# A change to a kernel

A Trainium2 kernel in raw Bass. Each change is traced through the code before it is run; then its result is given, and at the end why.

## The inputs

From the reference program:

~~~python
D_MODEL = 1024
BATCH = 1
SEQ = 256
DEPTH = 2
N_HEADS = 8
HEAD_DIM = 64
QK_WIDTH = 2 * N_HEADS * HEAD_DIM
V_WIDTH = N_HEADS * 2 * HEAD_DIM
Q_BLOCK = 128
ATTN_SCALE = HEAD_DIM ** -0.5
CONV_WIDTH = 31
D_FF = 3584
N_EXPERTS = 8
TOP_K = 2
PLE_DIM = 256
N_EVEN = (DEPTH + 1) // 2
N_ODD = DEPTH // 2
NORM_EPS = 1e-6
LN_EPS = 1e-5
kernel_name = 'hybrid_diffattn_conformer_moe_ple'
~~~

The reference program's inputs, by name, type and shape:

~~~text
x: float32 [1, 256, 1024]
p: float32 [2, 1, 256, 256]
mix_norm_g: float32 [2, 1024]
ffn_norm_g: float32 [2, 1024]
attn_w_qkv: float32 [1, 1024, 3072]
attn_w_o: float32 [1, 1024, 1024]
attn_g_q: float32 [1, 2, 64]
attn_g_k: float32 [1, 2, 64]
attn_lam_q1: float32 [1, 64]
attn_lam_k1: float32 [1, 64]
attn_lam_q2: float32 [1, 64]
attn_lam_k2: float32 [1, 64]
attn_g_sub: float32 [1, 128]
conv_w_pw1: float32 [1, 1024, 2048]
conv_b_pw1: float32 [1, 2048]
conv_w_dw: float32 [1, 31, 1024]
conv_b_dw: float32 [1, 1024]
conv_ln_g: float32 [1, 1024]
conv_ln_b: float32 [1, 1024]
conv_w_pw2: float32 [1, 1024, 1024]
conv_b_pw2: float32 [1, 1024]
ffn_w_gate: float32 [1, 1024, 3584]
ffn_w_up: float32 [1, 1024, 3584]
ffn_w_down: float32 [1, 3584, 1024]
moe_w_router: float32 [1, 1024, 8]
moe_b_router: float32 [1, 8]
moe_w_gate: float32 [1, 8, 1024, 3584]
moe_w_up: float32 [1, 8, 1024, 3584]
moe_w_down: float32 [1, 8, 3584, 1024]
ple_w_proj: float32 [2, 256, 1024]
ple_norm_g: float32 [2, 1024]
ple_gate_norm_g: float32 [2, 1024]
ple_w_gate: float32 [2, 1024, 1024]
~~~

## The kernel

This version passes the check below. Parts that the changes do not touch are left out, as marked.

~~~python
from contextlib import ExitStack
import concourse.bass as bass
from concourse import mybir
F32 = mybir.dt.float32
F32R = mybir.dt.float32r
I32 = mybir.dt.int32
ACT = mybir.ActivationFunctionType
ALU = mybir.AluOpType
AX = mybir.AxisListType.X
P = 128
CW = 512
UNIT = 2 * CW
N_CONSTS = 12
N_LATE = 6
PE_BLOCKS = [0, 1, 2, 3]
DVE_BLOCKS = [4, 5, 6, 7]
RING = 14
SPLIT = 4
def program(nc, x, p, mix_norm_g, ffn_norm_g, attn_w_qkv, attn_w_o, attn_g_q, attn_g_k,
# ... lines 20 to 24 left out
    _, S, D = x.shape
    T = S // P
    KT = D // P
    FF = ffn_w_gate.shape[2]
    STEPS = FF // CW
    NE = moe_w_router.shape[2]
    H = attn_w_o.shape[1] // P
    HD = P // 2
# ... lines 33 to 39 stand in the diff
    assert (T, KT, STEPS, NE, H, NQKV, NO) == (2, 8, 7, 8, 8, 6, 2) and 3 * STEPS * 2 % RING == 0
    EPS, LN_EPS = 1e-6, 1e-5
    NEG = -1e30
    U_QKV = 0
    U_WO = U_QKV + 4 * NQKV
    U_FFN = U_WO + 4 * NO
    JOB = 3 * STEPS * 4
    U_PROJ0 = U_FFN + JOB - 4
    U_GATE0 = U_FFN + JOB + 2
    U_PW1 = U_GATE0 + 4 * NO
    U_PW2 = U_PW1 + 16
    U_MOE = U_PW2 + 4 * NO
# ... lines 52 to 57 left out
    with ExitStack() as ctx:
        def sb(name, shape, dt=F32, to=ctx):
            return to.enter_context(nc.sbuf_tensor(name, shape, dt))
        def sem(name):
            return ctx.enter_context(nc.semaphore(name))
# ... lines 63 to 65 left out
        xres = sb("residual", [P, T, D])
        ident = sb("identity", [P, P])
        iota = sb("iota", [P, P])
# ... lines 69 to 77 left out
        jpos = sb("job_positions", [P, T, NCOL])
        jgate = sb("job_gates", [P, T, NCOL])
        jtab = sb("job_table", [1, 16], I32)
        def overlay(*specs):
            with ExitStack() as phase:
                return [sb(name, shape, dt, phase) for name, shape, dt in specs]
        hhi, = overlay(("h_rows_hi", [P, T, D], F32R))
        xn = sb("normed", [P, T, D])
        ahi, alo = overlay(("act_hi", [P, KT, S], F32R), ("act_lo", [P, KT, S], F32R))
        prob, amix, amixT, ident_r, mask_r = overlay(("prob", [P, 3, 2, 3 * P], F32), ("mixed_prob", [P, 2, 3 * P], F32),
                                    ("mixed_prob_T", [P, 2, 3 * P], F32),
                                    ("identity_r", [P, P], F32R), ("mask_r", [P, P], F32R))
        xehi, xelo, hlo = overlay(("job_act_hi", [P, KT, P], F32R), ("job_act_lo", [P, KT, P], F32R),
                                  ("h_rows_lo", [P, T, D], F32R))
        sb("act_region", [P, 2 * KT * S])
        v_sb, qT, kT, lamv = overlay(("values", [P, T, D], F32), ("q_T", [P, H, S], F32),
                                     ("k_T", [P, H, S], F32), ("lambda_vectors", [P, 4, HD], F32))
        sg, hid, hThi, hTlo, ysb, sel, selg, selT = overlay(
            ("silu_gate", [P, T, CW], F32), ("hidden", [P, T, CW], F32),
# ... lines 97 to 102 stand in the diff
        emb, _, sgm, gbc, pThi, pTlo = overlay(
            ("embedding", [P, T, D], F32), ("beside_hidden_T", [P, D], F32), ("gate_sigmoid", [P, T, CW], F32),
            ("norm_row", [P, D], F32), ("p_T_hi", [P, 2, S], F32R), ("p_T_lo", [P, 2, S], F32R))
        _, pnat = overlay(("before_p_rows", [P, 5 * D], F32), ("p_rows", [P, T, 2 * P], F32))
        sb("stage_region", [P, KT * (TAPS - 1 + S) + 2 * KT * S])
        NDIAG = 8
        def diag(n):
            at = CW + n % 4 * P
            return xn[:, n % NDIAG // 4, at:at + P]
        ps = ctx.enter_context(nc.psum_tensor("psum", [P, 8, CW], F32))
# ... lines 113 to 127 left out
        piece_in = [sem(f"piece_in{i}") for i in range(RING)]
        hi_done = sem("hi_done")
        lo_done = sem("lo_done")
        unit_used = sem("unit_used")
# ... lines 132 to 174 left out
        silu_done = sem("silu_done")
        h_done = sem("h_done")
        hT_ready = sem("hT_ready")
        hThi_done = sem("hThi_done")
        hTlo_done = sem("hTlo_done")
# ... lines 180 to 204 left out
        log_ready = sem("logits_ready")
        r_step = sem("router_exp")
        rm_done = sem("route_mask_done")
        cnt_ready = sem("counts_ready")
        tab_done = sem("job_table_done")
        hf_done = sem("h_rows_done")
        hhi_done = sem("h_rows_hi_done")
# ... lines 212 to 217 stand in the diff
        selT_done = sem("one_hot_T_done")
        y_done = sem("y_done")
        sc_ready = sem("scatter_ready")
        sc_done = sem("scatter_added")
        dve_seq = sem("dve_seq")
        act_seq = sem("act_seq")
        out_ready = sem("out_ready")
        stored = sem("stored")
# ... lines 226 to 233 stand in the diff
            def to(self, n):
                while self.next < n:
                    self.one(self.next, self.j)
                    self.next += 1
        class Order:
            def __init__(self, eng, s):
                self.eng, self.s, self.n = eng, s, 0
            def add(self, ins):
                ins.then_inc(self.s, 1)
                self.n += 1
                return self.n
            def wait(self, n):
                self.eng.wait_ge(self.s, n)
            def step(self, ins):
                self.wait(self.add(ins))
        def raw(u):
            return ring[:, (u // 2) % RING, (u % 2) * UNIT:(u % 2 + 1) * UNIT]
        block = ctx.enter_context(nc.Block())
        @block.sync
        def _(sp):
            def load(piece, src, j, kt=4):
                slot = piece % RING
                if piece >= RING:
                    sp.wait_ge(lo_done, after(2 * (piece - RING) + 2, JOB, j))
                dst = ring[:, slot, :].rearrange("p (t n) -> p t n", t=kt)
                sp.dma_start(dst, src).then_inc(piece_in[slot], 16)
# ... lines 260 to 263 left out
            def feed_forward(first, wg, wu, wd, j=None, proj=None):
                def rows(at, s):
# ... lines 266 to 268 left out
                at = first
# ... lines 270 to 281 left out
            for t in range(T):
                sp.dma_start(xres[:, t, :], x[0, t * P:(t + 1) * P, :]).then_inc(x_in, 16)
            tap_rows = conv_w_dw[0].rearrange("k (c n) -> (k c) n", n=P)
            for i in range(2):
                sp.dma_start(stage_t[i], tap_rows[i * TAPROWS:(i + 1) * TAPROWS, :]).then_inc(consts_in, 16)
            sp.wait_ge(consts_in, 16 * N_CONSTS)
# ... lines 288 to 291 left out
            feed_forward(U_FFN // 2, ffn_w_gate[0], ffn_w_up[0], ffn_w_down[0],
                         proj=ple_w_proj[0])
            for c in range(NO):
                columns((U_GATE0 + 4 * c) // 2, ple_w_gate[0], c)
            for i, c in enumerate((0, 2, 1, 3)):
                columns((U_PW1 + 4 * i) // 2, wpw1, c)
            for c in range(NO):
# ... lines 299 to 305 stand in the diff
                                           for w in (moe_w_gate, moe_w_up, moe_w_down)), j)
            load(U_PROJ1 // 2, ple_w_proj[1].rearrange("(t p) n -> p t n", p=P), jobs, 2)
            for c in range(NO):
                columns((U_GATE1 + 4 * c) // 2, ple_w_gate[1], c, jobs)
            for c in range(NO):
                for t in range(T):
                    sp.wait_ge(out_ready, T * c + t + 1)
                    sp.dma_start(out[0, t * P:(t + 1) * P, c * CW:(c + 1) * CW],
                                 xres[:, t, c * CW:(c + 1) * CW]).then_inc(stored, 16)
            sp.wait_ge(stored, 16 * NO * T)
        @block.gpsimd
        def _(pool):
            pool.memset(ident[:, :], 0.0).then_inc(pool_seq, 1)
# ... lines 319 to 329 left out
            for i, src in enumerate((attn_lam_q1, attn_lam_k1, attn_lam_q2, attn_lam_k2)):
                pool.dma_start(lamv[:, i, :], src.broadcast_to([P, HD])).then_inc(late_in, 16)
            pool.dma_start(wr[:, :, :], moe_w_router[0].rearrange("(t p) e -> p t e", p=P)).then_inc(late_in, 16)
            pool.dma_start(rbias[:, :], moe_b_router.broadcast_to([P, NE])).then_inc(late_in, 16)
            def embedding_inputs(i):
                pool.dma_start(pnat[:, :, :], p[i, 0].rearrange("(t p) d -> p t d", p=P)).then_inc(p_in, 16)
                pool.dma_start(gbc[:, :], ple_norm_g[i:i + 1, :].broadcast_to([P, D])).then_inc(p_in, 16)
# ... lines 337 to 339 left out
            pool.dma_start(cT[:, 0:4, 0:2 * P], conv_b_pw2[0:1, :].rearrange("a (c n) -> a c n", c=4)
                           .broadcast_to([P, 4, 2 * P])).then_inc(b_in, 16)
            pool.wait_ge(alo_done, 24)
            pool.dma_start(ysb[:, :], ffn_norm_g[1:2, :].broadcast_to([P, D])).then_inc(g_in, 16)
# ... lines 344 to 346 left out
        def _(pe):
            def wait_unit(u, j):
                pe.wait_ge(lo_done, after(u + 1, JOB, j))
# ... lines 350 to 353 left out
            def linear_unit(u, i, banks, tiles, j=None, ah=ahi, al=alo):
                wait_unit(u, j)
                s = u % SPLIT
                for k in range(2):
                    kt = 2 * i + k
                    cols = slice(k * CW, (k + 1) * CW)
                    for t in range(tiles):
                        rows = slice(t * P, (t + 1) * P)
                        last = three(ps[:, banks + t, :], ah[:, kt, rows], al[:, kt, rows],
                                     whi[:, s, cols], wlo[:, s, cols], kt == 0, kt == KT - 1)
                last.then_inc(unit_used, 1)
            def transpose_half(src, half, banks=4):
                for b in range(2):
                    bank = banks + 2 * half + b
                    for k in range(2):
                        for t in range(T):
                            kt = 4 * half + 2 * b + k
                            at = k * S + t * P
                            last = pe.transpose(ps[:, bank, at:at + P], src[:, t, kt * P:(kt + 1) * P],
                                                ident[:, :])
                    last.then_inc(tp_ready, 1)
# ... lines 375 to 387 left out
            def hidden_transpose(n, tiles, j):
                pe.wait_ge(h_done, after(n, STEPS, j))
                for t in range(tiles):
                    for k in range(4):
                        last = pe.transpose(ps[:, 2 // (3 - tiles) + t, k * P:(k + 1) * P],
                                            hid[:, t, k * P:(k + 1) * P], ident[:, :])
                last.then_inc(hT_ready, 1)
            def down(u, n, s, tiles, j, side=lambda place: None):
                pe.wait_ge(hTlo_done, after(n, STEPS, j))
                for i in range(4):
                    half = i // 2
                    wait_unit(u + i, j)
                    for k in range(2):
                        kt = 2 * (i % 2) + k
                        cols = slice(k * CW, (k + 1) * CW)
# ... lines 403 to 515 left out
            def p_project(u, j, i):
                pe.wait_ge(pTlo_done, i + 1)
                for k in range(2):
                    wait_unit(u + k, j)
                    s = (u + k) % SPLIT
                    for t in range(T):
                        if j is None and k == 0 and t == 1:
                            pe.wait_ge(hTlo_done, STEPS)
                        for half in range(2):
                            rows, cols = slice(t * P, (t + 1) * P), slice(half * CW, (half + 1) * CW)
                            last = three(ps[:, 2 * t + half, :], pThi[:, k, rows], pTlo[:, k, rows],
# ... lines 527 to 549 left out
            for c in range(4):
                pe.wait_ge(chunk_free, C_PW1 + c - 1)
                for i in range(4):
# ... lines 553 to 556 left out
                    for k in range(2):
                        kt = 2 * i + k
                        for b in range(4):
                            cols = slice(k * CW + b * P, k * CW + (b + 1) * P)
                            bank, at = 2 * (c % 2) + b // 2, (b % 2) * S
                            last = three(ps[:, bank, at:at + S], whi[:, u % SPLIT, cols],
                                         wlo[:, u % SPLIT, cols], ahi[:, kt, :], alo[:, kt, :],
                                         kt == 0 and b % 2 == 0, kt == KT - 1, skip_group_check=True)
                    last.then_inc(unit_used, 1)
                    if c == 0 and i == 1:
                        x_transpose(3, 1)
                if c == 0:
                    pe.wait_ge(rdiag_done, 1)
                    for t in range(T):
                        last = pe.matmul(ps[:, 4, t * P:(t + 1) * P], ones[:, :],
                                         xn[:, 0, S + t * P:S + (t + 1) * P], start=True, stop=True)
                    last.then_inc(rbc_ready, 1)
# ... lines 574 to 582 left out
            for n, ch in enumerate(PE_BLOCKS + DVE_BLOCKS):
# ... lines 584 to 587 left out
                last = pe.matmul(ps[:, 0, 0:S], ones[:, :], cy[:, ch, :], start=n == 0, stop=n == KT - 1)
            last.then_inc(mean_ready, 1)
            for b in range(KT):
                pe.wait_ge(csq_done, b // 4 + 1)
                last = pe.matmul(ps[:, 3, 0:S], ones[:, :], csq[:, b, :], start=b == 0, stop=b == KT - 1)
            last.then_inc(var_ready, 1)
            linear(U_PW2, C_PW2, NO, 5, update=4)
            x_transpose(4, 1)
            for t in range(T):
                rows = slice(t * P, (t + 1) * P)
                for kt in range(KT):
                    pe.wait_ge(alo_done, 24 + kt // 2 + 1)
                    for a in (ahi, alo):
                        last = pe.matmul(ps[:, 0, 2 * t * NE:2 * (t + 1) * NE], a[:, kt, rows], wr2[:, kt, :],
                                         start=kt == 0 and a is ahi, stop=kt == KT - 1 and a is alo)
            last.then_inc(log_ready, 1)
# ... lines 604 to 611 left out
            def gather(bank):
                for k in range(4):
                    kt = 4 * (bank - 2) + k
                    cols = slice(kt * P, (kt + 1) * P)
                    for t in range(T):
                        pe.matmul(ps[:, bank, k * P:(k + 1) * P], hhi[:, t, cols], sel[:, t, :],
                                  start=t == 0, stop=False)
                        last = pe.matmul(ps[:, bank, k * P:(k + 1) * P], hlo[:, t, cols], sel[:, t, :],
                                         start=False, stop=t == T - 1)
                last.then_inc(xe_ready, 1)
            pe.wait_ge(hlo_done, T)
            pe.wait_ge(sel_done, 1)
# ... lines 624 to 636 stand in the diff
                        gather(2)
                    if place == STEPS + 1:
                        gather(3)
                    if place == STEPS + 4:
                        scatter(0)
                def scatter(half):
# ... lines 643 to 649 stand in the diff
                feed_forward(U_MOE, STEPS, 1, j, side, xehi, xelo)
                scatter(1)
            pe.wait_ge(hf_done, 2 * T)
            pe.wait_ge(xelo_done, 2 * small_jobs + 2)
            for half in range(2):
                transpose_half(xn, half, 0)
            pe.wait_ge(alo_done, 4 * 7 + 4)
            with pe.If(small_jobs < jobs):
# ... lines 658 to 664 stand in the diff
            x_transpose(5, 1)
            p_project(U_PROJ1, jobs, 1)
            gate(U_GATE1, 8, jobs, lambda c: None)
        @block.scalar
        def _(act):
            def split_hi(u, j):
                act.wait_ge(piece_in[(u // 2) % RING],
                            after(16 * (u // 2 // RING + 1), 16 * (JOB // 2 // RING), j))
                if u >= SPLIT:
                    act.wait_ge(unit_used, after(u - SPLIT + 1, JOB, j))
                act.activation(whi[:, u % SPLIT, :], raw(u), ACT.Copy).then_inc(hi_done, 1)
            split = Splitter(split_hi)
            own = Order(act, act_seq)
            rows = [(V_MIX, mix_norm_g, 16), (V_FFN, ffn_norm_g, 16), (V_PLEG, ple_gate_norm_g, 16),
# ... lines 679 to 683 left out
            for at, src in ((V_GQ, attn_g_q), (V_GK, attn_g_k)):
                act.dma_start(kT[at:at + 1, 0, 0:P], src.rearrange("l c n -> l (c n)")).then_inc(consts_in, 16)
            act.dma_start(kT[V_GSUB:V_GSUB + 1, 0, 0:P], attn_g_sub).then_inc(consts_in, 16)
            def square_half(r, half):
                act.wait_ge(x_half, 2 * (r - 1) + half + 1)
                cols = slice(half * CW, (half + 1) * CW)
                act.activation(xn[:, 0, cols], xres[:, 0, cols], ACT.Square,
                               accum_out=ssq[:, 2 * half:2 * half + 1]).then_inc(ssq_a, 1)
            def root(r):
                act.wait_ge(sum_done, r)
                act.activation(std, ssum, ACT.Sqrt, bias=eps, scale=1.0 / D).then_inc(std_done, 1)
            def hi_half(tp, half, gain, banks=4):
                for b in range(2):
                    act.wait_ge(tp_ready, tp + 2 * half + b + 1)
                    for k in range(2):
                        kt = 4 * half + 2 * b + k
                        ins = act.activation(ahi[:, kt, :], ps[:, banks + 2 * half + b, k * S:(k + 1) * S],
                                             ACT.Copy, scale=gain(kt))
                    ins.then_inc(ahi_done, 1)
# ... lines 703 to 705 left out
            act.activation(xn[:, 0, :], xres[:, 0, :], ACT.Square, accum_out=ssum[:, 0:1]).then_inc(first_a, 1)
            act.wait_ge(first_a, 1)
            act.wait_ge(first_d, 1)
            act.activation(std, ssum, ACT.Sqrt, bias=eps, scale=1.0 / D).then_inc(first_std, 1)
# ... lines 710 to 712 left out
            def qk_transposed(c):
                act.wait_ge(qkT_ready, c + 1)
                dst, gain = (qT, V_GQ) if c < 2 else (kT, V_GK)
                for t in range(T):
                    ins = act.activation(dst[:, 4 * (c % 2):4 * (c % 2) + 4, t * P:(t + 1) * P],
                                         ps[:, 4 + t, :].rearrange("p (h n) -> p h n", h=4), ACT.Copy,
                                         scale=vecs[:, gain:gain + 1])
                ins.then_inc(qkT_done, 1)
            for c in range(NQKV):
                q = U_QKV + 4 * c + 3
                pair = ps[:, 2 * (c % 2):2 * (c % 2) + 2, :]
                if c < 4:
                    split.to(q + 4)
                    act.wait_ge(unit_used, q + 1)
                    if c:
                        act.wait_ge(qk_ssq, c)
                    act.activation(xn[:, :, CW:D], pair, ACT.Square).then_inc(qk_sq, 1)
# ... lines 730 to 733 left out
                else:
                    split.to(q + 4)
                    act.wait_ge(unit_used, q + 1)
                    act.activation(v_sb[:, :, (c - 4) * CW:(c - 3) * CW], pair, ACT.Copy).then_inc(v_done, 1)
            act.activation(ident_r[:, :], ident[:, :], ACT.Copy)
            act.activation(mask_r[:, :], mask[:, :], ACT.Copy).then_inc(mask_r_done, 1)
            act.wait_ge(late_in, 16 * N_LATE)
            act.activation(wr2[:, :, 0:NE], wr[:, :, :], ACT.Copy).then_inc(wr_done, 1)
            act.wait_ge(lam_part, 1)
            act.activation(lamexp, lamsum, ACT.Exp).then_inc(lam_part, 1)
            def exps(h):
# ... lines 745 to 747 left out
                for t in range(T):
                    for c in range(2):
                        i = 4 * (h % 3) + 2 * t + c
                        keys = slice(0, P) if t == 0 else slice(P, 3 * P)
                        ins = act.activation(prob[:, h % 3, c, keys], ps[:, 2 * (h % 2) + c, keys], ACT.Exp,
# ... lines 753 to 819 left out
            def embed_root(i, u_proj, j):
                act.wait_ge(unit_used, after(u_proj + 2, JOB, j))
                for t in range(T):
                    ins = act.activation(emb[:, t, :], ps[:, 2 * t:2 * t + 2, :].rearrange("p b n -> p (b n)"),
# ... lines 824 to 861 left out
            act.activation(xn[:, 1, S:2 * S], ps[:, 4, 0:S], ACT.Copy).then_inc(rbc_done, 1)
            def sigmoids(cc):
                act.wait_ge(glu_in, cc + 1)
                for b in range(4):
                    ch = 4 * cc + b
                    ins = act.activation(csq[:, b, :], csq[:, b, :], ACT.Sigmoid,
                                         bias=vecs[:, V_BPW1 + KT + ch:V_BPW1 + KT + ch + 1])
                ins.then_inc(glu_sig, 1)
            def diagonals(first, n):
                for m in range(first, n):
# ... lines 872 to 874 left out
                    at = k * KT + PE_BLOCKS[i]
                    act.activation(diag(m), ident[:, :], ACT.Copy, scale=taps[:, at:at + 1]).then_inc(diag_done, 1)
# ... lines 877 to 893 left out
            act.activation(xn[:, 0, 0:S], ps[:, 0, 0:S], ACT.Copy, scale=1.0 / D).then_inc(mean_done, 1)
# ... lines 895 to 898 left out
            act.wait_ge(var_ready, 1)
            act.activation(xn[:, 0, CW:CW + S], ps[:, 3, 0:S], ACT.Sqrt, bias=lneps,
                           scale=1.0 / D).then_inc(cstd_done, 1)
            for b in range(KT):
                act.wait_ge(cn_done, b // 2 + 1)
                act.activation(csq[:, b, :], cy[:, b, :], ACT.Silu, bias=vecs[:, V_LNB + b:V_LNB + b + 1],
                               scale=vecs[:, V_LNG + b:V_LNG + b + 1]).then_inc(cs_done, 1)
# ... lines 906 to 916 stand in the diff
            for t in range(T):
                act.wait_ge(hf_done, t + 1)
                act.activation(hhi[:, t, :], hrow[:, t, :], ACT.Copy).then_inc(hhi_done, 1)
            act.wait_ge(r_step, 1)
            act.activation(small[:, 140:142], small[:, 138:140], ACT.Exp).then_inc(r_step, 1)
            def gather_hi(n, j):
                for b in range(2):
                    act.wait_ge(xe_ready, after(n + b + 1, 2, j))
# ... lines 925 to 935 stand in the diff
                        act.wait_ge(selT_ready, j + 1)
                        act.activation(selT[:, :], ps[:, 3, 0:S], ACT.Copy).then_inc(selT_done, 1)
                split.j, split.next = j, U_MOE + 4
                u = feed_forward(U_MOE, STEPS, 1, j, side)
                gather_hi(2, j)
                for half in range(2):
                    split.to(u + 6 + half)
                    act.wait_ge(unit_used, after(u + 2 * half + 2, JOB, j))
                    act.activation(ysb[:, half * CW:(half + 1) * CW], ps[:, 4 + 2 * half, :],
                                   ACT.Copy).then_inc(y_done, 1)
# ... lines 946 to 955 left out
            act.activation(pThi[:, :, :], ps[:, 0, :].rearrange("p (k n) -> p k n", k=2),
                           ACT.Copy).then_inc(pThi_done, 1)
# ... lines 958 to 969 left out
        def _(dve):
            def split_lo(u, j):
                dve.wait_ge(hi_done, after(u + 1, JOB, j))
                dve.tensor_tensor(wlo[:, u % SPLIT, :], raw(u), whi[:, u % SPLIT, :].bitcast(F32),
                                  ALU.subtract).then_inc(lo_done, 1)
            split = Splitter(split_lo)
            own = Order(dve, dve_seq)
            def square_half(r, half):
                cols = slice(half * CW, (half + 1) * CW)
# ... lines 979 to 988 left out
            def lo_half(m, half, gain, banks=4):
                for b in range(2):
                    dve.wait_ge(ahi_done, 4 * m + 2 * half + b + 1)
                    for k in range(2):
                        kt = 4 * half + 2 * b + k
                        src = ps[:, banks + 2 * half + b, k * S:(k + 1) * S]
                        if gain is None:
                            ins = dve.tensor_tensor(alo[:, kt, :], src, ahi[:, kt, :].bitcast(F32), ALU.subtract)
                        else:
                            ins = dve.scalar_tensor_tensor(alo[:, kt, :], src, gain(kt),
                                                           ahi[:, kt, :].bitcast(F32), ALU.mult, ALU.subtract)
                    ins.then_inc(alo_done, 1)
            def add_half(half, q, banks, r):
                dve.wait_ge(unit_used, q + 1)
                cols = xres[:, :, half * CW:(half + 1) * CW]
                dve.tensor_tensor(cols, cols, ps[:, banks:banks + 2, :], ALU.add).then_inc(x_half, 1)
# ... lines 1005 to 1211 left out
            own.wait(n)
            dve.sem_inc(rdiag_done, 1)
            own.step(dve.memset(cT[:, :, 0:TAPS - 1], 0.0))
            def glu_scale(cc):
                dve.wait_ge(unit_used, U_PW1 + 8 * cc + 8)
# ... lines 1217 to 1222 left out
                dve.sem_inc(chunk_free, 2)
            def glu(cc):
# ... lines 1225 to 1230 left out
                own.wait(n)
                dve.sem_inc(glu_done, 1)
# ... lines 1233 to 1241 left out
            for k in range(TAPS):
                for ch in DVE_BLOCKS:
# ... lines 1244 to 1248 left out
                    own.wait(last_of[ch])
                    ins = dve.scalar_tensor_tensor(cy[:, ch, :], src, w, cy[:, ch, :], ALU.mult, ALU.add)
                    if k < TAPS - 1:
                        last_of[ch] = own.add(ins)
                    else:
                        ins.then_inc(conv_done, 1)
            dve.wait_ge(mean_done, 1)
            for b in range(2):
                dve.tensor_tensor(cy[:, 4 * b:4 * b + 4, :], cy[:, 4 * b:4 * b + 4, :],
                                  xn[:, 0:1, 0:S].broadcast_to([P, 4, S]), ALU.subtract).then_inc(cent_done, 1)
            dve.wait_ge(cstd_done, 1)
            own.step(dve.reciprocal(xn[:, 1, 0:S], xn[:, 0, CW:CW + S]))
            for b in range(4):
                dve.tensor_tensor(cy[:, 2 * b:2 * b + 2, :], cy[:, 2 * b:2 * b + 2, :],
                                  xn[:, 1:2, 0:S].broadcast_to([P, 2, S]), ALU.mult).then_inc(cn_done, 1)
            for b in range(4):
                dve.wait_ge(ahi_done, 20 + b + 1)
                dve.tensor_tensor(alo[:, 2 * b:2 * b + 2, :], csq[:, 2 * b:2 * b + 2, :],
                                  ahi[:, 2 * b:2 * b + 2, :].bitcast(F32), ALU.subtract).then_inc(alo_done, 1)
            dve.wait_ge(b_in, 16)
            for t in range(T):
                row4 = xres[:, t, :].rearrange("p (a n) -> p a n", a=4)
                n = own.add(dve.tensor_tensor(row4, row4, cT[:, 0:4, 0:2 * P], ALU.add))
            own.wait(n)
            q = U_PW2 + 3
            split.to(q + 4)
            add_half(0, q, 0, 4)
# ... lines 1276 to 1284 stand in the diff
            lo_half(6, 1, vec(V_FFN + KT))
            root(4)
            dve.wait_ge(g_in, 16)
            for t in range(T):
                dve.scalar_tensor_tensor(hrow[:, t, :], xres[:, t, :], rstd[:, t:t + 1], ysb[:, :],
                                         ALU.mult, ALU.mult).then_inc(hf_done, 1)
            m12, g12 = small[:, 128:132], small[:, 132:136]
            pick = small[:, 112:128].rearrange("p (t e) -> p t e", t=T)
            tmp = selT[:, :].rearrange("p (i n) -> p i n", n=16)
            e3 = lambda i: tmp[:, i, :].rearrange("p (t e) -> p t e", t=T)
            back, oh1, oh2, cand, l2 = e3(0), e3(1), e3(2), e3(3), e3(4)
# ... lines 1296 to 1299 left out
            for part in range(2):
                for t in range(T):
                    at = (2 * t + part) * NE
# ... lines 1303 to 1305 left out
                own.wait(n)
# ... lines 1307 to 1316 left out
            dve.sem_inc(rm_done, 1)
            dve.tensor_tensor(small[:, 138:140], m12[:, 2:4], m12[:, 0:2], ALU.subtract).then_inc(r_step, 1)
            for t in range(T):
                dve.wait_ge(hhi_done, t + 1)
                dve.tensor_tensor(hlo[:, t, :], hrow[:, t, :], hhi[:, t, :].bitcast(F32),
                                  ALU.subtract).then_inc(hlo_done, 1)
# ... lines 1323 to 1326 left out
            own.step(dve.tensor_tensor(oh1, oh1, row(g12[:, 0:2]), ALU.mult))
            own.step(dve.tensor_tensor(oh2, oh2, row(g12[:, 2:4]), ALU.mult))
            pos8, gate8 = e3(10), e3(11)
            own.step(dve.tensor_tensor(gate8, oh1, oh2, ALU.add))
            FAR = 10000.0
            dve.wait_ge(cnt_ready, 1)
            own.step(dve.tensor_scalar(pos8, ps[:, 1, 0:2 * NE].rearrange("p (t e) -> p t e", t=T), FAR, None, ALU.add))
            own.step(dve.tensor_tensor(pos8, pos8, pick, ALU.mult))
            own.step(dve.tensor_scalar(pos8, pos8, -FAR, None, ALU.add))
            dve.tensor_copy(jgate[:, :, 0:1], gate8[:, :, 0:1])
# ... lines 1337 to 1377 stand in the diff
            for i, (v, _) in enumerate(rows_of):
                n = own.add(dve.tensor_tensor(grid(1 + i), hot, by_expert(v), ALU.mult))
            own.wait(n)
# ... lines 1381 to 1392 stand in the diff
                for b in range(2):
                    dve.wait_ge(xehi_done, after(n + b + 1, 2, j))
                    dve.tensor_tensor(xelo[:, 4 * b:4 * b + 4, :],
                                      ps[:, 2 + b, :].rearrange("p (k n) -> p k n", k=4),
# ... lines 1397 to 1405 stand in the diff
                        one_hot(bass.ds(j + 1, 1))
                split.j, split.next = j, U_MOE + 4
                u = feed_forward(U_MOE, STEPS, 1, j, side)
                gather_lo(2, j)
                for k in range(4):
                    half, t = k // 2, k % 2
                    if k != 1:
                        split.to(u + (6, 6, 7, 8)[k])
                    dve.wait_ge(sc_ready, 4 * j + k + 1)
                    cols = xres[:, t, half * CW:(half + 1) * CW]
                    dve.tensor_tensor(cols, cols, ps[:, 5 + 2 * t, :], ALU.add).then_inc(sc_done, 1)
            dve.wait_ge(xe_ready, 2 * small_jobs + 2)
# ... lines 1418 to 1423 left out
            with dve.If(small_jobs < jobs):
                with dve.Fori(small_jobs, jobs) as j:
                    split.j, split.next = j, U_MOE + 4
                    u = feed_forward(U_MOE, STEPS, T, j, lambda place, u: None)
                    for half in range(2):
                        split.to(u + 2 * half + 5)
                        dve.wait_ge(unit_used, after(u + 2 * half + 2, JOB, j))
                        for t in range(T):
                            cols = xres[:, t, half * CW:(half + 1) * CW]
                            dve.scalar_tensor_tensor(cols, ps[:, 4 + 2 * half + t, :], jgate[:, t, bass.ds(j, 1)],
# ... lines 1434 to 1440 stand in the diff
                              pThi[:, :, :].bitcast(F32), ALU.subtract).then_inc(pTlo_done, 1)
            for half in range(2):
                lo_half(8, half, vec(V_PLEG + KT))
            for half in range(2):
                square_half(5, half)
            split.to(U_GATE1 + 4)
            root(5)
# ... lines 1448 to 1471 left out
~~~

## The check

Each version is built for the chip and then run in the instruction-level simulator with its race detector on. The run must end, and the outputs must be finite and agree with the reference within bounds. A version can fail by a data race, a semaphore race, a deadlock, NaN or inf, wrong values, a read of memory that it has not written, or a refusal by the build. The simulator fills memory that was never written with NaN and refuses most reads of bytes that still belong to an earlier tile.

## Change 1, to the kernel above

~~~diff
--- before.py
+++ after.py
@@ -33,7 +33,8 @@
     TAPS = conv_w_dw.shape[1]
     NQKV = attn_w_qkv.shape[2] // CW
     NO = D // CW
-    MAXFULL = (2 * S) // (P + 1)
+    LIGHT = P // 2
+    HW = CW // 2
     MAXJOBS = NE + 1
     NCOL = MAXJOBS + 1
     LAM0 = 0.2
@@ -97,6 +98,10 @@
             ("hidden_T_hi", [P, T, CW], F32R), ("hidden_T_lo", [P, T, CW], F32R),
             ("expert_out", [P, D], F32), ("one_hot", [P, T, P], F32R),
             ("one_hot_gated", [P, T, P], F32), ("one_hot_gated_T", [P, S], F32))
+        _, hTf, _, lanes = overlay(("before_hidden_T", [P, 2 * T * CW], F32), ("hidden_T", [P, 2, P], F32),
+                                   ("between", [P, 2 * T * CW - 2 * P + D + 2 * T * P + S], F32),
+                                   ("paired_lanes", [P, P], F32))
+        xe = sg[:, 1, :].rearrange("p (k n) -> p k n", k=KT)
         hrow, = overlay(("h_rows", [P, T, D], F32))
         cT, cy, csq = overlay(("conv_in_T", [P, KT, TAPS - 1 + S], F32), ("conv_out_T", [P, KT, S], F32),
                               ("conv_square", [P, KT, S], F32))
@@ -212,6 +217,8 @@
         hlo_done = sem("h_rows_lo_done")
         sel_done = sem("one_hot_done")
         xe_ready = sem("gather_ready")
+        xe_done = sem("gather_done")
+        selg_done = sem("one_hot_gated_done")
         xehi_done = sem("gather_hi_done")
         xelo_done = sem("gather_lo_done")
         selT_ready = sem("one_hot_T_ready")
@@ -226,8 +233,9 @@
         def after(n, per, j):
             return n if j is None else j * per + n
         def job_counts(eng):
-            return (eng.snap(eng.value_load(jtab[0:1, NCOL:NCOL + 1], min_val=NE - MAXFULL, max_val=NE + 1)),
-                    eng.snap(eng.value_load(jtab[0:1, NCOL + 1:NCOL + 2], min_val=NE, max_val=MAXJOBS)))
+            return (eng.snap(eng.value_load(jtab[0:1, NCOL:NCOL + 1], min_val=1, max_val=NE)),
+                    eng.snap(eng.value_load(jtab[0:1, NCOL + 1:NCOL + 2], min_val=2, max_val=MAXJOBS - 1)),
+                    eng.snap(eng.value_load(jtab[0:1, NCOL + 2:NCOL + 3], min_val=NE, max_val=MAXJOBS)))
         class Splitter:
             def __init__(self, one):
                 self.next, self.one, self.j = 0, one, None
@@ -299,7 +307,7 @@
                 columns((U_PW2 + 4 * c) // 2, wpw2, c)
             feed_forward(U_MOE // 2, moe_w_gate[0, 0], moe_w_up[0, 0], moe_w_down[0, 0])
             sp.wait_ge(tab_done, 1)
-            _, jobs = job_counts(sp)
+            _, _, jobs = job_counts(sp)
             with sp.Fori(1, jobs) as j:
                 e = sp.snap(sp.value_load(jtab[0:1, bass.ds(j, 1)], min_val=0, max_val=NE - 1))
                 feed_forward(U_MOE // 2, *(w[0, bass.ds(e, 1), :, :].rearrange("a k n -> (a k) n")
@@ -624,13 +632,79 @@
             gather(2)
             gather(3)
             pe.wait_ge(tab_done, 1)
-            small_jobs, jobs = job_counts(pe)
-            with pe.Fori(0, small_jobs) as j:
+            light_jobs, small_jobs, jobs = job_counts(pe)
+            def select_transpose(j):
+                pe.wait_ge(selg_done, j + 1)
+                for t in range(T):
+                    last = pe.transpose(ps[:, 3, t * P:(t + 1) * P], selg[:, t, :], ident[:, :])
+                last.then_inc(selT_ready, 1)
+            with pe.Fori(0, light_jobs) as j:
+                def light_unit(u, lhs, bank, first, last):
+                    slot = (u // 2) % RING
+                    pe.wait_ge(piece_in[slot], after(16 * (u // 2 // RING + 1), 16 * (JOB // 2 // RING), j))
+                    for k in range(2):
+                        for half in range(2):
+                            rows = slice(half * LIGHT, (half + 1) * LIGHT)
+                            cols = slice(k * CW + half * HW, k * CW + (half + 1) * HW)
+                            ins = pe.matmul(ps[rows, bank, 0:HW], lhs(k, half), raw(u)[:, cols],
+                                            start=first and k == 0, stop=last and k == 1)
+                    ins.then_inc(lo_done, 1)
+                def light_linear(u, bank, i):
+                    light_unit(u + i, lambda k, half: xe[:, 2 * i + k, :], bank, i == 0, i == 3)
+                def light_transpose(n):
+                    pe.wait_ge(h_done, after(n, STEPS, j))
+                    for f in range(2):
+                        last = pe.transpose(ps[:, 1, f * P:(f + 1) * P], hid[:, 0, f * P:(f + 1) * P], ident[:, :])
+                    last.then_inc(hT_ready, 1)
+                def light_down(u, n, s):
+                    pe.wait_ge(hThi_done, after(n, STEPS, j))
+                    for i in range(4):
+                        tile_half = i % 2
+                        light_unit(u + i, lambda k, half: hTf[:, k, tile_half * LIGHT:(tile_half + 1) * LIGHT],
+                                   4 + 2 * (i // 2), s == 0 and i % 2 == 0, s == STEPS - 1 and i % 2 == 1)
+                pe.sem_inc(unit_used, JOB)
+                pe.wait_ge(xe_done, 2 * j + 2)
+                pe.wait_ge(xelo_done, 2 * j + 2)
+                u = U_MOE
+                for s in range(STEPS):
+                    n = STEPS + s
+                    pe.wait_ge(silu_done, after(n, STEPS, j))
+                    for i in range(4):
+                        light_linear(u, 0, i)
+                        if i == 1 and s:
+                            light_transpose(n)
+                    u += 4
+                    if s:
+                        if s == 1:
+                            pe.wait_ge(sc_done, 4 * j + 4)
+                        light_down(u, n, s - 1)
+                        u += 4
+                    else:
+                        pe.wait_ge(hThi_done, after(n, STEPS, j))
+                        pe.wait_ge(hTlo_done, after(n, STEPS, j))
+                    if s == 2:
+                        select_transpose(j)
+                    for i in range(4):
+                        light_linear(u, 1, i)
+                    u += 4
+                pe.wait_ge(selT_done, j + 1)
+                pe.wait_ge(sel_done, j + 2)
+                gather(2)
+                light_transpose(2 * STEPS)
+                gather(3)
+                light_down(u, 2 * STEPS, STEPS - 1)
+                pe.wait_ge(y_done, 2 * j + 2)
+                for t in range(T):
+                    for half in range(2):
+                        rows = slice(half * LIGHT, (half + 1) * LIGHT)
+                        pe.matmul(ps[:, (5, 7, 6, 4)[2 * t + half], :], selT[rows, t * P:(t + 1) * P],
+                                  ysb[rows, 0:CW], start=True, stop=True).then_inc(sc_ready, 1)
+            with pe.Fori(light_jobs, small_jobs) as j:
                 def side(place):
+                    if place == 0:
+                        pe.wait_ge(sc_done, 4 * j + 4)
                     if place == 2:
-                        for t in range(T):
-                            last = pe.transpose(ps[:, 3, t * P:(t + 1) * P], selg[:, t, :], ident[:, :])
-                        last.then_inc(selT_ready, 1)
+                        select_transpose(j)
                     if place == STEPS:
                         pe.wait_ge(selT_done, j + 1)
                         pe.wait_ge(sel_done, j + 2)
@@ -643,7 +717,7 @@
                     pe.wait_ge(y_done, 2 * j + (half + 1))
                     for t in range(T):
                         if half:
-                            pe.wait_ge(sc_done, 4 * j + (t + 1))
+                            pe.wait_ge(sc_done, 4 * j + (t + 5))
                         pe.matmul(ps[:, 5 + 2 * t, :], selT[:, t * P:(t + 1) * P],
                                   ysb[:, half * CW:(half + 1) * CW], start=True, stop=True).then_inc(sc_ready, 1)
                 pe.wait_ge(xelo_done, 2 * j + 2)
@@ -658,7 +732,7 @@
                 with pe.Fori(small_jobs, jobs) as j:
                     def full_side(place):
                         if place == 0:
-                            pe.wait_ge(sc_done, 4 * j)
+                            pe.wait_ge(sc_done, 4 * j + 4)
                     feed_forward(U_MOE, STEPS, T, j, full_side)
             p_transpose(1, 0)
             x_transpose(5, 0)
@@ -906,11 +980,9 @@
                 if b % 2:
                     act.wait_ge(cs_done, b + 1)
                     act.activation(ahi[:, b - 1:b + 1, :], csq[:, b - 1:b + 1, :], ACT.Copy).then_inc(ahi_done, 1)
-            q = U_PW2 + 7
-            split.to(q + 2)
+            split.to(U_MOE)
             square_half(4, 0)
             hi_half(20, 0, vec(V_FFN + KT))
-            split.to(q + 4)
             square_half(4, 1)
             hi_half(20, 1, vec(V_FFN + KT))
             root(4)
@@ -925,11 +997,44 @@
                     act.activation(xehi[:, 4 * b:4 * b + 4, :],
                                    ps[:, 2 + b, :].rearrange("p (k n) -> p k n", k=4),
                                    ACT.Copy).then_inc(xehi_done, 1)
+            def gather_light(n, j):
+                for b in range(2):
+                    act.wait_ge(xe_ready, after(n + b + 1, 2, j))
+                    act.activation(xe[:, 4 * b:4 * b + 4, :],
+                                   ps[:, 2 + b, :].rearrange("p (k n) -> p k n", k=4)[:, :, 0:LIGHT],
+                                   ACT.Copy).then_inc(xe_done, 1)
+            gather_light(0, None)
             gather_hi(0, None)
+            act.wait_ge(tab_done, 1)
+            light_jobs, small_jobs, jobs = job_counts(act)
+            with act.Fori(0, light_jobs) as j:
+                def hidden_T(n):
+                    act.wait_ge(hT_ready, after(n, STEPS, j))
+                    act.activation(hTf[:, :, :], ps[:, 1, 0:2 * P].rearrange("p (f n) -> p f n", f=2),
+                                   ACT.Copy).then_inc(hThi_done, 1)
+                act.sem_inc(hi_done, JOB)
+                u = U_MOE
+                for s in range(STEPS):
+                    n = STEPS + s
+                    if s:
+                        hidden_T(n)
+                    act.wait_ge(lo_done, after(u + 4, JOB, j))
+                    act.wait_ge(h_done, after(n, STEPS, j))
+                    act.activation(sg[:, 0, 0:HW], ps[:, 0, 0:HW], ACT.Silu).then_inc(silu_done, 1)
+                    if s == 2:
+                        act.wait_ge(selT_ready, j + 1)
+                        act.activation(selT[:, :], ps[:, 3, 0:S], ACT.Copy).then_inc(selT_done, 1)
+                    u += 12 if s else 8
+                hidden_T(2 * STEPS)
+                gather_light(2, j)
+                gather_hi(2, j)
+                for half in range(2):
+                    act.wait_ge(lo_done, after(u + 2 * half + 2, JOB, j))
+                    act.activation(ysb[:, half * HW:(half + 1) * HW], ps[:, 4 + 2 * half, 0:HW],
+                                   ACT.Copy).then_inc(y_done, 1)
+            split.j, split.next = light_jobs, U_MOE
             split.to(U_MOE + 4)
-            act.wait_ge(tab_done, 1)
-            small_jobs, jobs = job_counts(act)
-            with act.Fori(0, small_jobs) as j:
+            with act.Fori(light_jobs, small_jobs) as j:
                 def side(place, u):
                     if place == 2:
                         split.to(u + 8)
@@ -1276,9 +1381,8 @@
             dve.sem_inc(chunk_free, 1)
             square_half(4, 0)
             q += 4
-            split.to(q + 2)
+            split.to(U_MOE)
             lo_half(6, 0, vec(V_FFN + KT))
-            split.to(q + 4)
             add_half(1, q, 2, 4)
             dve.sem_inc(chunk_free, 1)
             square_half(4, 1)
@@ -1337,41 +1441,50 @@
             own.step(dve.tensor_copy(jpos[:, :, 0:1], pos8[:, :, 0:1]))
             def one_hot(col):
                 for t in range(T):
-                    dve.tensor_scalar(sel[:, t, :], iota[:, :], jpos[:, t, col], None, ALU.is_equal)
-                    ins = dve.tensor_scalar(selg[:, t, :], iota[:, :], jpos[:, t, col], jgate[:, t, col],
+                    ins = dve.tensor_scalar(sel[:, t, :], iota[:, :], jpos[:, t, col], None, ALU.is_equal)
+                ins.then_inc(sel_done, 1)
+            def one_hot_gated(col, slots):
+                for t in range(T):
+                    ins = dve.tensor_scalar(selg[:, t, :], slots[:, :], jpos[:, t, col], jgate[:, t, col],
                                             ALU.is_equal, ALU.mult)
-                ins.then_inc(sel_done, 1)
+                ins.then_inc(selg_done, 1)
             one_hot(slice(0, 1))
-            over, full, upto, shift, before, column = (tmp[:, 5 + i, 0:NE] for i in (0, 1, 2, 3, 7, 8))
+            count, key, rank, column = (tmp[:, 5 + i, 0:NE] for i in range(4))
+            above = tmp[:, 9, :].rearrange("p (c e) -> p c e", c=2)
             trow = tmp[:, 14, :]
-            iota_e, over0, n_small = iota[:, 0:NE], over[:, 0:1], trow[:, NCOL:NCOL + 1]
-            rest = tmp[:, 15, 0:1]
-            own.step(dve.tensor_scalar(over, ps[:, 1, 2 * NE:3 * NE], P + 0.5, None, ALU.is_gt))
-            own.step(dve.memset(trow, 0.0))
-            own.step(dve.tensor_copy(full, over))
-            own.step(dve.memset(full[:, 0:1], 0.0))
-            own.step(dve.tensor_copy(upto, full))
-            for d in (1, 2, 4):
-                own.step(dve.tensor_copy(shift, upto))
-                own.step(dve.tensor_tensor(upto[:, d:NE], shift[:, d:NE], shift[:, 0:NE - d], ALU.add))
-            own.step(dve.tensor_tensor(before, upto, full, ALU.subtract))
-            own.step(dve.tensor_scalar(rest, upto[:, NE - 1:NE], -1.0, float(NE), ALU.mult, ALU.add))
-            own.step(dve.tensor_tensor(n_small, rest, over0, ALU.add))
-            own.step(dve.tensor_scalar(trow[:, NCOL + 1:NCOL + 2], over0, float(NE), None, ALU.add))
-            own.step(dve.scalar_tensor_tensor(rest, rest, 1.0, over0, ALU.add, ALU.mult))
-            own.step(dve.tensor_scalar(rest, rest, -1.0, None, ALU.add))
-            own.step(dve.scalar_tensor_tensor(column, before, 2.0, iota_e, ALU.mult, ALU.subtract))
-            own.step(dve.scalar_tensor_tensor(column, column, n_small, full, ALU.add, ALU.mult))
-            own.step(dve.tensor_tensor(column, column, before, ALU.subtract))
-            own.step(dve.tensor_tensor(column, column, iota_e, ALU.add))
+            heavy = tmp[:, 15, 0:2]
+            n_light, n_small, n_jobs = (trow[:, NCOL + i:NCOL + i + 1] for i in range(3))
+            iota_e = iota[:, 0:NE]
+            own.step(dve.tensor_copy(count, ps[:, 1, 2 * NE:3 * NE]))
+            own.step(dve.tensor_scalar(count[:, 0:1], count[:, 0:1], -float(LIGHT), None, ALU.add))
             dve.wait_ge(hf_done, T)
+            dve.memset(trow, 0.0)
+            own.step(dve.scalar_tensor_tensor(key, count, float(NE), iota_e, ALU.mult, ALU.add))
             NJ = NCOL - 1
             grid = lambda i: ysb[:, i * P:i * P + NJ * NE].rearrange("p (c e) -> p c e", e=NE)
             by_expert = lambda v: v.unsqueeze(1).broadcast_to([P, NJ, NE])
-            hot, is_rest = grid(0), ysb[:, P - NJ:P]
-            own.step(dve.tensor_tensor(hot, iota[:, 1:NCOL].unsqueeze(2).broadcast_to([P, NJ, NE]),
+            larger = ysb[:, 0:NE * NE].rearrange("p (e o) -> p e o", o=NE)
+            n = own.add(dve.tensor_tensor(larger, key.unsqueeze(1).broadcast_to([P, NE, NE]),
+                                          key.unsqueeze(2).broadcast_to([P, NE, NE]), ALU.is_gt))
+            dve.tensor_scalar(above[:, 0, :], count, P + 0.5, None, ALU.is_gt)
+            n1 = own.add(dve.tensor_scalar(above[:, 1, :], count, LIGHT + 0.5, None, ALU.is_gt))
+            n2 = own.add(dve.tensor_scalar(n_jobs, count[:, 0:1], 0.5, float(NE), ALU.is_gt, ALU.add))
+            own.wait(n)
+            dve.reduce_sum(rank, larger, AX)
+            own.wait(n1)
+            own.step(dve.reduce_sum(heavy, above, AX))
+            own.step(dve.tensor_scalar(heavy[:, 0:1], heavy[:, 0:1], 1.0, None, ALU.max))
+            own.step(dve.scalar_tensor_tensor(heavy[:, 1:2], heavy[:, 0:1], 1.0, heavy[:, 1:2], ALU.add, ALU.max))
+            own.wait(n2)
+            dve.tensor_tensor(n_light, n_jobs, heavy[:, 1:2], ALU.subtract)
+            own.step(dve.tensor_tensor(n_small, n_jobs, heavy[:, 0:1], ALU.subtract))
+            own.step(dve.scalar_tensor_tensor(column, rank, -1.0, n_jobs.broadcast_to([P, NE]), ALU.mult, ALU.add))
+            dve.tensor_scalar(oh1[:, :, 0:1], pos8[:, :, 0:1], LIGHT - 0.5, None, ALU.is_gt)
+            hot = grid(0)
+            own.step(dve.tensor_tensor(hot, iota[:, 2:NCOL + 1].unsqueeze(2).broadcast_to([P, NJ, NE]),
                                        by_expert(column), ALU.is_equal))
-            own.step(dve.tensor_scalar(is_rest, iota[:, 1:NCOL], rest, None, ALU.is_equal))
+            dve.tensor_scalar(pos8[:, :, 0:1], pos8[:, :, 0:1], -float(LIGHT), None, ALU.add)
+            own.step(dve.tensor_tensor(gate8[:, :, 0:1], gate8[:, :, 0:1], oh1[:, :, 0:1], ALU.mult))
             rows_of = [(iota_e, trow[:, 1:NCOL])]
             for t in range(T):
                 rows_of += [(pos8[:, t, :], jpos[:, t, 1:NCOL]), (gate8[:, t, :], jgate[:, t, 1:NCOL])]
@@ -1381,12 +1494,6 @@
             for i, (_, dst) in enumerate(rows_of):
                 n = own.add(dve.reduce_sum(dst, grid(1 + i), AX))
             own.wait(n)
-            for t in range(T):
-                own.step(dve.tensor_scalar(rest, pos8[:, t, 0:1], -float(P), None, ALU.add))
-                own.step(dve.scalar_tensor_tensor(jpos[:, t, 1:NCOL], is_rest, rest, jpos[:, t, 1:NCOL],
-                                                  ALU.mult, ALU.add))
-                own.step(dve.scalar_tensor_tensor(jgate[:, t, 1:NCOL], is_rest, gate8[:, t, 0:1],
-                                                  jgate[:, t, 1:NCOL], ALU.mult, ALU.add))
             own.step(dve.tensor_copy(jtab[0:1, :], trow[0:1, :]))
             dve.sem_inc(tab_done, 1)
             def gather_lo(n, j):
@@ -1397,9 +1504,36 @@
                                       xehi[:, 4 * b:4 * b + 4, :].bitcast(F32),
                                       ALU.subtract).then_inc(xelo_done, 1)
             gather_lo(0, None)
-            small_jobs, jobs = job_counts(dve)
+            light_jobs, small_jobs, jobs = job_counts(dve)
+            for i in range(2):
+                n = own.add(dve.tensor_copy(lanes[:, i * LIGHT:(i + 1) * LIGHT], iota[:, 0:LIGHT]))
+            own.wait(n)
+            dve.sem_inc(sc_done, 4)
+            with dve.Fori(0, light_jobs) as j:
+                dve.sem_inc(hTlo_done, STEPS)
+                one_hot_gated(bass.ds(j, 1), lanes)
+                u = U_MOE + 8
+                for s in range(STEPS):
+                    n = STEPS + s + 1
+                    dve.wait_ge(silu_done, after(n, STEPS, j))
+                    dve.wait_ge(lo_done, after(u, JOB, j))
+                    dve.wait_ge(hT_ready, after(n - 1, STEPS, j))
+                    dve.tensor_tensor(hid[:, 0, 0:HW], sg[:, 0, 0:HW], ps[:, 1, 0:HW], ALU.mult).then_inc(h_done, 1)
+                    if s == 3:
+                        dve.wait_ge(selT_ready, j + 1)
+                        one_hot(bass.ds(j + 1, 1))
+                    u += 12
+                gather_lo(2, j)
+                for k in range(4):
+                    t, half = k // 2, k % 2
+                    dve.wait_ge(sc_ready, 4 * j + k + 1)
+                    cols = xres[:, t, :].rearrange("p (h o n) -> p h o n", h=2, o=2)[:, :, half, :]
+                    dve.tensor_tensor(cols, cols, ps[:, (5, 7, 6, 4)[k], :].rearrange("p (h n) -> p h n", h=2),
+                                      ALU.add).then_inc(sc_done, 1)
+            split.j, split.next = light_jobs, U_MOE
             split.to(U_MOE + 4)
-            with dve.Fori(0, small_jobs) as j:
+            with dve.Fori(light_jobs, small_jobs) as j:
+                one_hot_gated(bass.ds(j, 1), iota)
                 def side(place, u):
                     if place == 3:
                         dve.wait_ge(selT_ready, j + 1)
@@ -1434,7 +1568,7 @@
                                                      cols, ALU.mult, ALU.add).then_inc(sc_done, 1)
                     split.to(U_MOE + JOB + 4)
             split.j, split.next = jobs, U_MOE + 4
-            dve.wait_ge(sc_done, jobs * 4)
+            dve.wait_ge(sc_done, jobs * 4 + 4)
             dve.sem_inc(x_half, 2)
             dve.wait_ge(pThi_done, 2)
             dve.tensor_tensor(pTlo[:, :, :], ps[:, 0, :].rearrange("p (k n) -> p k n", k=2),
~~~

### Trace

1. The diff, hunk by hunk.
- Constants: `LIGHT` = 64, `HW` = 256; `MAXFULL` goes.
- New overlay: `hTf` [P,2,128] and `lanes` [P,128] in the stage region; `xe` is a view of `sg[:, 1, :]`, 8×64.
- New semaphores `xe_done`, `selg_done`; `job_counts` returns three values.
- SP: unpacks three counts only.
- PE: a light loop with fp32 matmuls straight from `raw(u)` into banks 0, 1, 4, 6, transposes into banks 1 and 3, scatter into banks 5, 7, 6, 4. PE now increments `lo_done`. `sc_done` waits gain 4.
- ACT: splitting stops at `U_MOE`; `gather_light` reads banks 2, 3; a light loop writes `hTf`, `sg`, `selT`, `ysb`.
- DVE: splitting stops at `U_MOE`; `one_hot` is split in two; the job table is rebuilt; a light loop; the final `sc_done` wait gains 4.

2. Does the new overlay land on live bytes? In floats per partition: `sg` 0–1023, `hid` 1024–2047, `hThi` 2048–3071, `hTlo` 3072–4095, `ysb` 4096–5119, `sel` 5120–5375, `selg` 5376–5631, `selT` 5632–5887. `hTf` starts at 2048. `between` is 2048−256+1024+512+256 = 3584, so `lanes` is 5888–6015. The region holds 8·(30+256)+4096 = 6384 if `TAPS` is 31, so it fits, and `lanes` overlaps nothing in the expert overlay. DVE writes `lanes` and does `own.wait(n)` before its first read. `hTf` is written by `hidden_T` before `light_down`, through `hThi_done`.

3. Semaphore totals per light job. JOB = 84. PE: units per step are 8, then 12×6, then the last `light_down` 4, so 84 increments of `lo_done`; `unit_used` +84, `hi_done` +84, `hTlo_done` +7. `silu_done`, `h_done`, `hT_ready` (6+1) and `hThi_done` (6+1) each get 7. `xe_ready`, `xe_done`, `xehi_done`, `xelo_done`, `y_done` get 2, `sc_ready` and `sc_done` 4. With the pre-added `sc_done` 4, job 0 waits for 4, job 1 for 8, and the end for `jobs*4+4`. The ring index repeats per job because 42 % 14 = 0. After the loop, `split.to(U_MOE + 4)` with `j = light_jobs` waits `unit_used` ≥ 84·L + u − 3, and the value is U_MOE + 84·L, enough for u up to U_MOE+3. The totals agree, so no cycle follows from counts.

4. Are the counts in bounds? `heavy[0]` ≥ 1 and `heavy[1]` ≥ `heavy[0]`+1, so with `n_jobs` in {8, 9}, `n_small` ≤ 8 and `n_light` ≤ 7. `column` = n_jobs − rank is matched against 2..10, so job c = n_jobs − rank − 1. With n_jobs = 8 the rank-7 expert gets column 1 and no job; then count[0] ≤ 0 after the −64, and its key is the smallest, so that expert is 0, served by job 0. `one_hot(j + 1)` reaches column 8 at most, below NCOL = 10.

5. Banks 0 and 1 in the light loop. Bank 0 is rewritten after `silu_done` ≥ n. The transpose into bank 1 waits `h_done` ≥ n, which DVE raises after reading bank 1. The up matmuls into bank 1 follow `light_down`'s wait on `hThi_done`, which ACT raises after reading the transposed bank; at s = 0 an explicit wait does it. The two halves write partitions 0–63 and 64–127, so each `start` clears only its own quadrants. `hid` is rewritten after `hT_ready` ≥ n−1. `hTf` is rewritten after `hT_ready`, raised by a transpose issued behind the previous `light_down`; the Trainium skill, page "TensorE: Matmul & The Clock Gate", has matmuls completing in program order. These accesses are ordered.

6. The scatter. Halves use rows 0–63 and 64–127, different row tiles, written into different banks (5, 7, then 6, 4), and banks 4 and 6 wait `y_done` ≥ 2j+2. The next job's `light_down` waits `sc_done` ≥ 4j+4. The medium loop's `place == 0` wait depends on where the left-out `feed_forward` calls `side`, which is not printed.

7. Who reads banks 2 and 3 after a gather? ACT now runs `gather_light(0, None)` and then `gather_hi(0, None)`. `gather_light` raises `xe_done` only. `gather_hi` b = 0 reads bank 2 and raises `xehi_done` to 1; DVE's `gather_lo` b = 0 then reads bank 2 while ACT reads bank 3. By then ACT has issued both its bank-2 reads, and the increment rides on the later one. DVE reads bank 3 after `xehi_done` = 2. The pairing stays on different banks.

8. Is `xe` rewritten while read? `gather_light(2, j)` waits `xe_ready` ≥ 2j+3, raised by `gather(2)`, issued after the last up matmuls. That closes it. The next write of bank 3 is `select_transpose`, behind the top waits `xe_done` and `xelo_done` ≥ 2j+2.

9. `selg` in the light loop. DVE writes `selg` for job j+1 at the top of its trip, after s = 3 of job j waited `selT_ready` ≥ j+1. Ordered. `sel` for j+1 is written after that same wait, which follows the previous gathers on PE.

10. New DVE neighbours without a wait. The Trainium skill, page "VectorE: DVE Perf Modes", says a same-engine read-after-write needs a semaphore. `dve.memset(trow, 0.0)` has no increment of its own but is followed by `own.step` on `key`, before `n_jobs` is written. `above[:, 0]` is covered by `n1`, `rank` by the step on `heavy`, `n_light` by the step on `n_small`, `oh1` by the step on `hot`. `hot` overwrites `larger` after `rank` was covered. The `pos8` shift follows the step on `hot`, so the `oh1` read of `pos8` is done, and the step on `gate8` covers it. `larger` overwrites `ysb` after `hf_done` ≥ T.

11. The early `dve.sem_inc(hTlo_done, STEPS)`. At the top of trip j DVE adds 7. PE waits `hTlo_done` ≥ 7+7j at s = 0 of job j. The value 7+7j is reached by DVE's increment at the top of trip j−1 (or the dense phase for j = 0); the next jump to 14+7j comes at DVE's top of trip j, and nothing orders it against PE's wait. For j = 0 both follow `tab_done`. The first value is already known to PE for j ≥ 1 through `h_done`; for j = 0 through the dense `down` wait at 7. The wait is therefore already satisfied, and the later increment changes nothing. In the first medium job, `down` waits 8+7L, above the 7+7L left by the light loop.

12. `act.sem_inc(hi_done, JOB)` and `pe.sem_inc(unit_used, JOB)`. Pending waits below U_MOE: DVE's `split_lo` waits precede `tab_done`, and ACT's increment follows it. DVE's `add_half(1, ...)` waits `unit_used` ≥ U_MOE before `tab_done` too. Waits for job L need values up to U_MOE+84L, reached at the top of the last light job; `split_hi` then writes `whi`, unused by light jobs, so the early release is harmless. `lo_done` passes from PE to DVE: DVE's `split_lo` follows its wait on the last `sc_ready`, after every PE increment.

13. Values and operands. Job 0 takes expert 0 positions 0–63, duplicated by `lanes` in `selg`; the rest is shifted by 64 with the gate masked. PSUM output at partition 64 with 64 columns and row operands both at 64 match the tile rule. The down contraction pairs `hTf[:, k, tile_half·64...]` with weight tile 2·tile_half+k, hidden columns half·256+f·128, which agrees. Output columns (h, o) map to bank h and partition half o.

14. Weighing. No certain fault was found. The riskiest new access is the reuse of bank 1 by transpose and up matmuls, closed by `pe.wait_ge(hThi_done, after(n, STEPS, j))`. Next come the bulk `sem_inc` jumps, which cross no pending wait, and the unprinted medium path. The version is expected to pass.

Verdict before the run: it passes the check (chance of passing: 62 in 100).

### Result

The version passed the check. It also gave the right result on a Trainium2 chip.

## Why change 1 passed

A near version failed with a data race:

~~~text
PsumBankConflict: PSUM bank conflict (core 0): Activation READ(psum) and the earlier PE WRITE(psum) both use PSUM bank 4, partitions 0-31, and nothing orders them: the earlier instruction is PE instruction #2889 and engine Activation is only synchronized with PE instructions through #2882.
Prior Instruction I-4169 :  PE Matmult out=[dt.float32@psum_set+2304:[[4096, 64], [1, 256]]] in=[dt.float32@weight_ring_set+9728:[[28672, 128], [1, 256]], dt.float32@hidden_T_set+192:[[256, 128], [1, 64]]] start_tensor_calc=False stop_tensor_calc=True tile_size=(128, 64) tile_position=(0, 0) 
[cut]
~~~

From that version to this one (the hunks that bear on the fault; one other is left out):

~~~diff
--- before.py
+++ after.py
@@ -647,9 +647,9 @@
                             rows = slice(half * LIGHT, (half + 1) * LIGHT)
                             cols = slice(k * CW + half * HW, k * CW + (half + 1) * HW)
-                            ins = pe.matmul(ps[rows, bank, at:at + HW], lhs(k, half), raw(u)[:, cols],
-                                            start=first and k == 0, stop=last and k == 1, **kw)
+                            ins = pe.matmul(ps[rows, bank, 0:HW], lhs(k, half), raw(u)[:, cols],
+                                            start=first and k == 0, stop=last and k == 1)
                     ins.then_inc(lo_done, 1)
                 def light_linear(u, bank, i):
-                    light_unit(u + i, lambda k, half: xe[:, 2 * i + k, :], bank, 0, i == 0, i == 3)
+                    light_unit(u + i, lambda k, half: xe[:, 2 * i + k, :], bank, i == 0, i == 3)
                 def light_transpose(n):
                     pe.wait_ge(h_done, after(n, STEPS, j))
@@ -662,6 +662,5 @@
                         tile_half = i % 2
                         light_unit(u + i, lambda k, half: hTf[:, k, tile_half * LIGHT:(tile_half + 1) * LIGHT],
-                                   4, (i // 2) * HW, s == 0 and i == 0, s == STEPS - 1 and i % 2 == 1,
-                                   skip_group_check=True)
+                                   4 + 2 * (i // 2), s == 0 and i % 2 == 0, s == STEPS - 1 and i % 2 == 1)
                 pe.sem_inc(unit_used, JOB)
                 pe.wait_ge(xe_done, 2 * j + 2)
@@ -1032,5 +1031,5 @@
                 for half in range(2):
                     act.wait_ge(lo_done, after(u + 2 * half + 2, JOB, j))
-                    act.activation(ysb[:, half * HW:(half + 1) * HW], ps[:, 4, half * HW:(half + 1) * HW],
+                    act.activation(ysb[:, half * HW:(half + 1) * HW], ps[:, 4 + 2 * half, 0:HW],
                                    ACT.Copy).then_inc(y_done, 1)
             split.j, split.next = light_jobs, U_MOE
~~~

The tightest place is the end of a light job. ACT copies the first down-projection half after `act.wait_ge(lo_done, after(u + 2 * half + 2, JOB, j))`, when only two of the last `light_down`'s four units are complete. `4 + 2 * (i // 2)` keeps this right: units 2 and 3 write bank 6 while ACT reads `ps[:, 4 + 2 * half, 0:HW]`, bank 4, which PE next writes after `pe.wait_ge(y_done, 2 * j + 2)`.

The near version put both halves in bank 4, at `(i // 2) * HW`, behind the same wait. The message's write starts at 2304 = 4·512 + 256 and reads `hidden_T_set+192` = 128 + 64: unit `i` = 3, `k` = 1. ACT is synchronized through #2882, seven instructions before #2889, which fits four matmuls of unit 2 and three of unit 3. The message is cut before it prints the read. In the light loop, the copy for `half` = 0 is the one printed ACT read of bank 4 that waits for only two units; the copy for `half` = 1 waits for all four.

The rule comes from the Trainium skill, page "PSUM — Partial Sum Buffer", and the message agrees: two engines in one bank and quadrant collide even on disjoint columns, and the reader can get wrong data. The near version on a chip: not run.

The trace in hindsight. One sentence of step 12 is wrong as stated: the bound U_MOE+84L holds only for ACT's first four waits on `unit_used`. DVE's `split_lo` waits on `hi_done` from U_MOE+84L+1 upward, above the bulk increments, and ACT reaches `split.to(U_MOE + 4)` only after its light loop, so nothing is released early. The step's conclusion stands. Steps 3, 5 and 12 carried the forecast: 84 units per job, bank 1 ordered by `h_done` and `hThi_done`, bulk increments crossing no pending wait.

The closest risk went untested: no step set ACT's `ysb` copy from bank 4 against the last two `light_down` units still running. Step 6 checked only the scatter's writes and the writes that follow them, step 13 noted the bank per half only for values, and step 14 ranked bank 1 first.

Steps 6, 11 (the dense wait at 7, and 8+7L) and 13 (weight tile layout) rested on left-out lines. The medium loop runs at least once, since `heavy[1]` exceeds `heavy[0]`, so the pass and the chip result settle step 6's doubt for these inputs.

To carry over. When one engine starts copying part of a matmul result out of PSUM on a partial semaphore count, list the matmuls still to run after that count and check that none writes the same bank and quadrant unless it is ordered after the copy; disjoint columns do not separate them.
